# A change to a kernel

A Trainium2 kernel in Tile for eight cores. Each change is traced through the code before it is run; then its result is given, and at the end why.

## The inputs

From the reference program:

~~~python
D_MODEL = 1024
BATCH = 1
SEQ = 512
DEPTH = 2
SSM_WIDTH = D_MODEL // 2
SSM_GROUP = 16
SSM_GROUPS = SSM_WIDTH // SSM_GROUP
SSM_STATE = 64
SSM_DT_MIN = 1e-3
SSM_DT_MAX = 1e-1
RET_HEADS = 4
RET_QK_DIM = D_MODEL // 16
RET_V_DIM = 2 * RET_QK_DIM
RET_QK_WIDTH = RET_HEADS * RET_QK_DIM
RET_V_WIDTH = RET_HEADS * RET_V_DIM
RET_CHUNK = 128
RET_THETA = 10000.0
ATT_HEADS = 8
ATT_HEAD_DIM = 64
ATT_WIDTH = ATT_HEADS * ATT_HEAD_DIM
MOBA_BLOCK = 256
MOBA_TOPK = 3
ATT_Q_CHUNK = 128
ROPE_THETA = 500000.0
ROPE_DIM = ATT_HEAD_DIM // 4
N_BRANCH = 3
FFN_HIDDEN = 2816
CONV_WIDTH = 3
NORM_EPS = 1e-6
NEG_INF = -1e30
IN_SPLITS = [SSM_WIDTH, RET_QK_WIDTH, RET_QK_WIDTH, RET_V_WIDTH, RET_V_WIDTH,
             ATT_WIDTH, ATT_WIDTH, ATT_WIDTH, N_BRANCH * D_MODEL]
N_IN = sum(IN_SPLITS)
kernel_name = "hybrid_s5_retention_moba_convffn"
~~~

The reference program's inputs, by name, type and shape, before any split over the cores:

~~~text
x: bfloat16 [1, 512, 1024]
norm1_g: bfloat16 [2, 1024]
w_in: bfloat16 [2, 1024, 6656]
ssm_lambda_re: bfloat16 [2, 32, 64]
ssm_lambda_im: bfloat16 [2, 32, 64]
ssm_log_dt: bfloat16 [2, 32]
ssm_b_re: bfloat16 [2, 32, 64, 16]
ssm_b_im: bfloat16 [2, 32, 64, 16]
ssm_c_re: bfloat16 [2, 32, 16, 64]
ssm_c_im: bfloat16 [2, 32, 16, 64]
ssm_d: bfloat16 [2, 512]
ssm_w_glu: bfloat16 [2, 512, 512]
ret_gn_g: bfloat16 [2, 512]
attn_qn_g: bfloat16 [2, 64]
attn_kn_g: bfloat16 [2, 64]
w_br_ssm: bfloat16 [2, 512, 1024]
w_br_ret: bfloat16 [2, 512, 1024]
w_br_att: bfloat16 [2, 512, 1024]
w_o: bfloat16 [2, 1024, 1024]
norm2_g: bfloat16 [2, 1024]
ffn_w_up: bfloat16 [2, 1024, 5632]
ffn_conv_w: bfloat16 [2, 3, 5632]
ffn_conv_b: bfloat16 [2, 5632]
ffn_w_down: bfloat16 [2, 2816, 1024]
~~~

## The kernel

This version passes the check below. Parts that the changes do not touch are left out, as marked.

~~~python
import contextlib
import math
import numpy as np
import ml_dtypes
import concourse.bass as bass
import concourse.tile as tile
from concourse import mybir
F32 = mybir.dt.float32
F16 = mybir.dt.float16
BF16 = mybir.dt.bfloat16
ALU = mybir.AluOpType
ACTF = mybir.ActivationFunctionType
AXX = mybir.AxisListType.X
D = 1024
L = 512
NL = 2
EPS = 1e-6
NCHUNK = 2
T = L // NCHUNK
TH = T // 2
NT = T // 128
CS = 8
NH = TH // CS
NN = T // CS
FT = [(0, 128), (128, 128), (256, 96)]
MAGIC = 1.5 * 2.0 ** 23
TAGS = {"E": "B", "O": "C", "F": "D", "G": "A"}
STAG = {"junk": "q1", "r1": "q1", "r2": "q2", "BSP": "fng", "fnr2": "fnr", "fkr2": "fkr"}
TWO = {"p", "pts", "pr", "dgp", "mx", "sm", "vm", "rsq", "fth", "fgb", "fa1"}
# ... lines 30 to 63 left out
            sin[b] = -np.sin(ang)
            perm[a, b] = 1.0
            perm[b, a] = 1.0
    decay = np.zeros((8, 128, L))
    m = np.arange(128)[:, None]
    c = np.arange(L)[None, :]
    for r in range(8):
        g = 1.0 - 2.0 ** (-5.0 - (r // 2))
        rel = c - m
        decay[r] = np.where(rel >= 0, np.exp(np.log(g) * np.maximum(rel, 0)), 0.0)
    mask = np.where(np.arange(128)[None, :] <= np.arange(128)[:, None], 0.0, -1e30)
    eye = np.eye(128)
    swap = np.zeros((128, 128))
    for p in range(64):
        swap[p, p + 64] = 1.0
        swap[p + 64, p] = 1.0
    gm = np.zeros((128, 4))
    for row in range(128):
        gm[row, (row % 64) // 16] = 1.0
    misc = np.zeros((128, 96), np.float32)
    misc[:, 0:9] = np.arange(9)[None, :]
    misc[:, 9:17] = np.arange(8)[None, :]
    misc[:, 17:25] = 8 * np.arange(8)[None, :]
    misc[:, 73:77] = gm
    misc[:64, 77] = -1.0
    misc[64:, 77] = 1.0
    misc[:64, 78] = 0.125
    misc[64:, 78] = 1.0
    misc[:64, 79] = 1.0
    misc[64:, 79] = 0.125
    f16 = np.concatenate([cos, sin, perm, eye, swap, -swap, 2.0 * eye], axis=1).astype(np.float16)
    b16 = np.concatenate([eye, mask], axis=1).astype(ml_dtypes.bfloat16)
    ident2 = np.concatenate([np.eye(64), np.eye(64)], axis=0)
    f32 = np.concatenate([eye, misc, ident2], axis=1).astype(np.float32)
    return f16, b16, f32, decay.astype(np.float32)
def kernel(tc, ins, outs):
    nc = tc.nc
    pid = nc.partition_id()
    Kernel(tc, nc, ins, outs, pid).run()
def weave(*gens):
    gens = list(gens)
    while gens:
        for g in list(gens):
            try:
                next(g)
            except StopIteration:
                gens.remove(g)
def steps(n, *gens):
    for _ in range(n):
        for g in gens:
            next(g, None)
class Kernel:
    def __init__(self, tc, nc, ins, outs, pid):
        self.tc, self.nc, self.ins, self.outs, self.pid = tc, nc, ins, outs, pid
    def run(self):
        tc = self.tc
        with (
            tc.sbuf_pool(name="const", bufs=1) as self.cp,
            tc.sbuf_pool(name="wts", bufs=1) as self.wp,
            tc.sbuf_pool(name="act", bufs=1) as self.ap,
            tc.sbuf_pool(name="tmp", bufs=2) as self.tp,
            tc.sbuf_pool(name="setup", bufs=1) as self.sup,
            tc.psum_pool(name="pmm", bufs=2) as self.pmm,
            tc.psum_pool(name="psc", bufs=2) as self.psc,
            tc.psum_pool(name="pst", bufs=1) as self.pst,
        ):
            self.body()
    def mm(self, ch, shape=(128, 512), dt=F32):
        return self.pmm.tile(list(shape), dt, name=f"mm{ch}", tag=f"mm{ch}")
    def sc(self, shape=(128, 512), dt=F32):
        return self.psc.tile(list(shape), dt, name="sc", tag="sc")
    def st(self, ch, shape=(128, 512), dt=F32):
        return self.pst.tile(list(shape), dt, name=f"st{ch}", tag=f"st{ch}")
    def tmp(self, tag, shape, dt=F32):
        return self.tp.tile(list(shape), dt, name=tag, tag=tag, bufs=1 if tag in ("rb0", "rb1") else (2 if tag in TWO else NCHUNK))
    def stmp(self, tag, shape, dt=F32):
        return self.sup.tile(list(shape), dt, name=tag, tag=STAG.get(tag, tag))
    def act(self, out, in_, func, **kw):
        return self.nc.scalar.activation(out, in_, func, **kw)
    def stt(self, out, in0, scalar, in1, op0, op1):
        return self.nc.vector.scalar_tensor_tensor(out, in0, scalar, in1, op0, op1)
    def tt(self, out, a, b, op, eng=None):
        return (eng or self.nc.vector).tensor_tensor(out, a, b, op)
    def ts(self, out, a, s1, s2, op0, op1=None, eng=None):
        if op1 is None:
            return (eng or self.nc.vector).tensor_scalar(out, a, s1, None, op0)
        return (eng or self.nc.vector).tensor_scalar(out, a, s1, s2, op0, op1)
    def body(self):
        nc, cp = self.nc, self.cp
        f16, b16, f32, decay = _tables()
        df16 = nc.inline_tensor(f16, name="cf16")
        self.df16 = df16
        db16 = nc.inline_tensor(b16, name="cb16")
        df32 = nc.inline_tensor(f32, name="cf32")
        ddec = nc.inline_tensor(decay, name="cdec")
        n16 = f16.shape[1]
        self.x0tok = []
        for ch in range(NCHUNK):
            self.x0tok.append(self.ap.tile([128, NT, D], BF16, name=f"x0tok{ch}", tag=f"evB{ch}"))
        self.cb = cp.tile([128, 256], BF16, name="cb")
        nc.scalar.dma_start(out=self.cb[:], in_=db16[:, :])
        self.c16 = cp.tile([128, n16], F16, name="c16")
        nc.scalar.dma_start(out=self.c16[:, 1024:n16], in_=df16[:, 1024:n16])
        self.load_x0(0)
        self.c32 = cp.tile([128, f32.shape[1]], F32, name="c32")
        self.x0own = cp.tile([128, 4, 128], BF16, name="x0own")
        self.decay = cp.tile([128, L], F32, name="decay")
        c = self.c16
        self.COS, self.SIN = c[:, 0:512], c[:, 512:1024]
        self.PERM, self.ID16 = c[:, 1024:1152], c[:, 1152:1280]
        self.SWAP, self.NSWAP, self.ID2 = c[:, 1280:1408], c[:, 1408:1536], c[:, 1536:1664]
        self.IDB, self.MASK = self.cb[:, 0:128], self.cb[:, 128:256]
        self.ID32 = self.c32[:, 0:128]
        m = self.c32[:, 128:224]
        self.KIDX, self.NIDX, self.GM = m[:, 0:9], m[:, 9:25], m[:, 73:77]
        self.SGN, self.GQK = m[:, 77:78], m[:, 78:80]
        self.IDD = self.c32[:, 224:288]
        self.ones = cp.tile([128, 1], BF16, name="ones")
        nc.vector.memset(self.ones[:], 1.0)
        self.nhalf = cp.tile([128, 8], F32, name="nhalf")
        nc.vector.memset(self.nhalf[:], -0.5)
        wp = self.wp
        self.GP = wp.tile([128, 9, 320], F16, name="GP")
        self.BSP = wp.tile([128, 576], F16, name="BSP")
        self.KB = wp.tile([128, 8, 128], F16, name="KB")
        self.GLU = wp.tile([128, 8, 128], BF16, name="glu")
        self.W = [dict() for _ in range(NL)]
        self.S = {}
        self.load_small()
        nc.scalar.dma_start(out=self.c32[:], in_=df32[:, :])
        self.load_proj(0, lambda: self.load_x0(1))
        nc.sync.dma_start(out=self.decay[:], in_=ddec[bass.ds(self.pid, 1)].rearrange("o p f -> (o p) f"))
        nc.sync.dma_start(
            out=self.x0own[:],
            in_=self.ins["x"][0].rearrange("(a p) d -> p a d", p=128)[:, :, bass.ds(self.pid * 128, 128)],
        )
        self.load_glu(0)
        self.load_mid(0)
        self.load_ffn(0)
        self.prep_vec()
        self.prep_x0(0)
        self.norm0(0)
        self.prep_x0(1)
        self.norm0(1)
        self.prep_vec2()
        self.prep_tab()
        self.prep_small(0)
        weave(self.proj_qkv(0, 0))
        self.prep_ssm(0)
        self.retgate(0, 0)
        weave(self.attention(0, 0), self.gates(0, 0), self.ssm(0, 0))
        weave(self.retention(0, 0), self.proj_qkv(0, 1))
        self.prep_res()
        self.prep_conv(0)
        f1 = self.layer(0)
        self.reduce(0, 0)
        self.hold()
        steps(1, f1)
        self.norm(1, 0, "F")
        self.hold()
        p = [self.ssm(1, 0), self.proj_qkv(1, 0)]
        steps(1, f1, *p)
        weave(f1)
        steps(2, *p)
        self.reduce(0, 1)
        self.hold()
        weave(*p)
        self.retgate(1, 0)
        a = self.attention(1, 0)
        steps(2, a)
        self.norm(1, 1, "F")
        self.hold()
        weave(a, self.gates(1, 0))
        weave(self.retention(1, 0), self.proj_qkv(1, 1))
        self.prep_conv(1)
        f1 = self.layer(1)
        self.reduce(1, 0)
        self.hold()
        weave(f1)
        self.reduce(1, 1)
        self.release()
    def layer(self, l):
        p = [self.ssm(l, 1), self.attention(l, 1)]
        g = self.gates(l, 1)
        self.glu(l, 0)
        self.hold()
        steps(2, *p)
        self.retgate(l, 1)
        steps(1, g)
        self.merge(l, 0)
        self.hold()
        steps(2, *p)
        steps(1, g)
        self.wo(l, 0)
        self.hold()
        if l == 0:
            self.load_proj(1)
        weave(*p)
        steps(2, g)
        self.norm(l, 0, "D")
        self.hold()
        f0 = self.ffn(l, 0)
        r = self.retention(l, 1)
        steps(2, r, g)
        steps(1, f0)
        weave(r)
        self.glu(l, 1)
        self.hold()
        if l == 0:
            self.prep_small(1)
            self.prep_ssm(1)
        steps(1, f0)
        self.merge(l, 1)
        self.hold()
        if l == 0:
            self.load_glu(1)
            self.load_mid(1)
        steps(1, f0)
        self.wo(l, 1)
        self.hold()
        weave(f0)
        self.norm(l, 1, "D")
        self.hold()
        if l == 0:
            self.load_ffn(1)
        f1 = self.ffn(l, 1)
        steps(1, f1)
        return f1
    def hold(self):
        self.release()
        self.held = contextlib.ExitStack()
        for e in (mybir.EngineType.PE, mybir.EngineType.DVE, mybir.EngineType.Activation):
            last = [i for i in self.nc.cur_bb.bb.instructions if i.engine == e][-1]
            self.held.enter_context(self.tc.issue_after(last))
    def release(self):
        if getattr(self, "held", None) is not None:
            self.held.close()
        self.held = None
    def phase1(self, l, ch):
        weave(self.ssm(l, ch), self.proj_qkv(l, ch))
        self.retgate(l, ch)
        weave(self.attention(l, ch), self.gates(l, ch))
        weave(self.retention(l, ch))
    def mid(self, l, ch):
        self.glu(l, ch)
        self.merge(l, ch)
        self.wo(l, ch)
    def load_x0(self, ch):
        for a in range(NT):
            r = (ch * NT + a) * 128
            eng = self.nc.scalar if a == 1 and ch == 0 else self.nc.sync
            eng.dma_start(out=self.x0tok[ch][:, a, :], in_=self.ins["x"][0][r : r + 128, :])
    def load_proj(self, l, after=None):
        nc, pid = self.nc, self.pid
        w = self.W[l]
        src = self.ins["w_in"][l].rearrange("(k p) c -> p k c", p=128)
        def seg(name, width, parts, eng=nc.sync):
            t = self.wp.tile([128, 8, width], BF16, name=f"{name}{l}", tag=name)
            for o, off, n in parts:
                eng.dma_start(out=t[:, :, o : o + n], in_=src[:, :, bass.ds(off, n)])
            w[name] = t
        hp = pid * 64
        hh = (pid // 2) * 64
        other = (pid // 2) * 256 + 64 - pid * 64
        seg("wq", 128, [(0, hp + 2048, 64), (64, hh + 512, 64)])
        seg("wk", 128, [(0, hp + 2560, 64), (64, hh + 768, 64)])
        seg("wv", 192, [(0, hp + 3072, 64), (64, hp + 1024, 64), (128, other + 1024, 64)])
        if after is not None:
            after()
            nc.sync.dma_start(out=self.c16[:, 0:1024], in_=self.df16[:, 0:1024])
        seg("wu", 64, [(0, hp, 64)])
        seg("wgr", 64, [(0, hp + 1536, 64)])
        seg("wgt", 384, [(b * 128, pid * 128 + 3584 + b * 1024, 128) for b in range(3)])
    def load_small(self):
        nc, pid, ins = self.nc, self.pid, self.ins
        wp = self.wp
        g, e = nc.gpsimd, nc.scalar
        pg = wp.tile([12, 128], BF16, name="pg")
        g.dma_start(out=pg[0:8, :], in_=ins["norm1_g"][0].rearrange("(k p) -> k p", p=128))
        pl = wp.tile([24, 128], BF16, name="pl")
        for i, nm in enumerate(("ssm_lambda_re", "ssm_lambda_im")):
            e.dma_start(out=pl[i * 8 : i * 8 + 8, 0:64], in_=ins[nm].rearrange("l g p -> (l g) p"))
        ldt = wp.tile([128, 2, 4], BF16, name="ldt")
        g.dma_start(out=ldt[:], in_=ins["ssm_log_dt"][:, :].partition_broadcast(128))
        for i, nm in enumerate(("ssm_d", "ret_gn_g", "attn_qn_g", "attn_kn_g")):
            g.dma_start(out=pl[16 + 2 * i : 18 + 2 * i, 0:64], in_=ins[nm][:, :])
        ba1 = wp.tile([128, 8, 16], BF16, name="ba1")
        ba2 = wp.tile([128, 8, 16], BF16, name="ba2")
        bre = ins["ssm_b_re"].rearrange("l g p h -> p (l g) h")
        bim = ins["ssm_b_im"].rearrange("l g p h -> p (l g) h")
        g.dma_start(out=ba1[0:64], in_=bre)
        g.dma_start(out=ba1[64:128], in_=bim)
        g.dma_start(out=ba2[0:64], in_=bim)
        g.dma_start(out=ba2[64:128], in_=bre)
        cn = wp.tile([64, 2, 2, 64], BF16, name="cn")
        g.dma_start(out=cn[:, :, 0, :], in_=ins["ssm_c_re"].rearrange("l g h p -> (g h) l p"))
        g.dma_start(out=cn[:, :, 1, :], in_=ins["ssm_c_im"].rearrange("l g h p -> (g h) l p"))
        g.dma_start(out=pg[8:10, :], in_=ins["norm2_g"][:, bass.ds(pid * 128, 128)])
        g.dma_start(out=pg[10:12, :], in_=ins["norm1_g"][:, bass.ds(pid * 128, 128)])
        g.memset(self.GP[:], 0.0)
        g.memset(self.BSP[:], 0.0)
        g.memset(self.KB[:], 0.0)
        g.memset(self.GLU[:], 0.0)
        cw = wp.tile([4, 2, 2, 352], BF16, name="cw")
        for h in range(2):
            sl = bass.ds(pid * 352 + h * 2816, 352)
            g.dma_start(out=cw[0:3, :, h, :], in_=ins["ffn_conv_w"].rearrange("l j c -> j l c")[:, :, sl])
            g.dma_start(out=cw[3:4, :, h, :], in_=ins["ffn_conv_b"][:, :].unsqueeze(0)[:, :, sl])
        self.P = dict(pg=pg, pl=pl, ldt=ldt, cn=cn, ba1=ba1, ba2=ba2, cw=cw)
    def load_glu(self, l):
        nc, ins, glu = self.nc, self.ins, self.GLU
        gsrc = ins["ssm_w_glu"][l].rearrange("(r p) c -> p r c", p=64)
        nc.sync.dma_start(out=glu[0:64, :, 0:64], in_=gsrc)
        nc.sync.dma_start(out=glu[64:128, :, 64:128], in_=gsrc)
    def load_mid(self, l):
        nc, pid, ins, wp = self.nc, self.pid, self.ins, self.wp
        w = self.W[l]
        wra = wp.tile([128, 8, 128], BF16, name=f"wra{l}", tag="wra")
        nc.sync.dma_start(out=wra[0:64], in_=ins["w_br_ret"][l].rearrange("(r p) c -> p r c", p=64))
        nc.sync.dma_start(out=wra[64:128], in_=ins["w_br_att"][l].rearrange("(r p) c -> p r c", p=64))
        ws = wp.tile([128, 8, 128], BF16, name=f"ws{l}", tag="ws")
        ssrc = ins["w_br_ssm"][l].rearrange("(r p) c -> p r c", p=64)
        nc.sync.dma_start(out=ws[0:64], in_=ssrc)
        nc.sync.dma_start(out=ws[64:128], in_=ssrc)
        wo = wp.tile([128, 8, 128], BF16, name=f"wo{l}", tag="wo")
        nc.sync.dma_start(out=wo[:], in_=ins["w_o"][l].rearrange("(r p) c -> p r c", p=128))
        w.update(glu=self.GLU, wra=wra, ws=ws, wo=wo)
    def load_ffn(self, l):
        nc, pid, ins, wp = self.nc, self.pid, self.ins, self.wp
        w = self.W[l]
        src = ins["ffn_w_up"][l].rearrange("(k p) c -> p k c", p=128)
        up = wp.tile([128, 8, 704], BF16, name=f"up{l}", tag="up")
        for h in range(2):
            for k in range(0, 8, 4):
                nc.sync.dma_start(
                    out=up[:, k : k + 4, h * 352 : h * 352 + 352],
                    in_=src[:, k : k + 4, bass.ds(pid * 352 + h * 2816, 352)],
                )
        dn = wp.tile([128, 3, 1024], BF16, name=f"dn{l}", tag="dn")
        for i, (o, n) in enumerate(FT):
            nc.sync.dma_start(out=dn[0:n, i, :], in_=ins["ffn_w_down"][l][o : o + n, :])
        w.update(up=up, dn=dn)
    def prep_vec(self):
        nc, wp = self.nc, self.wp
        ps = self.st(0, (128, 12), BF16)
        nc.tensor.transpose(ps[:, 0:8], self.P["pg"][0:8], self.IDB[0:8, 0:8])
        pg = wp.tile([128, 8], F32, name="pgc")
        nc.vector.tensor_copy(pg[:], ps[:, 0:8])
        self.pg = pg
    def prep_vec2(self):
        nc, wp, P = self.nc, self.wp, self.P
        pl = P["pl"]
        nc.vector.tensor_copy(pl[:, 64:128], pl[:, 0:64])
        ps = self.st(1, (128, 40), BF16)
        nc.tensor.transpose(ps[:, 0:24], pl[:], self.IDB[0:24, 0:24])
        nc.tensor.transpose(ps[:, 24:36], P["pg"][:], self.IDB[0:12, 0:12])
        pc = wp.tile([128, 36], F32, name="pc")
# ... lines 421 to 427 left out
    def prep_small(self, l):
        nc, wp = self.nc, self.wp
        w, pc = self.W[l], self.pc
        gq = wp.tile([128, 2], F32, name=f"gq{l}")
        nc.vector.tensor_copy(gq[:], self.GQK)
        self.tt(gq[0:64, 0:1], pc[0:64, 20 + l : 21 + l], self.GQK[0:64, 0:1], ALU.mult)
        self.tt(gq[0:64, 1:2], pc[0:64, 22 + l : 23 + l], self.GQK[0:64, 1:2], ALU.mult)
        for src, tn in ((self.COS, "rtc"), (self.SIN, "rts")):
            t = wp.tile([128, 2, L], F16, name=f"{tn}{l}", tag=tn)
            for i in range(2):
                self.ts(t[:, i, :], src, gq[:, i : i + 1], None, ALU.mult)
            w[tn] = t
    def prep_conv(self, l):
        nc, wp = self.nc, self.wp
        w = self.W[l]
        pcw = self.st(1, (128, 6, 4), BF16)
        cwc = wp.tile([128, 6, 4], F32, name=f"cwc{l}")
        for h in range(2):
            for i, (o, n) in enumerate(FT):
                nc.tensor.transpose(pcw[0:n, i * 2 + h, :], self.P["cw"][:, l, h, o : o + n], self.IDB[0:4, 0:4])
        nc.vector.tensor_copy(cwc[:, 0:4, :], pcw[:, 0:4, :])
        nc.vector.tensor_copy(cwc[0:96, 4:6, :], pcw[0:96, 4:6, :])
        w["cwc"] = cwc
        hb = wp.tile([128, 3], F32, name=f"hb{l}")
        for i, (o, n) in enumerate(FT):
            self.ts(hb[0:n, i : i + 1], cwc[0:n, 2 * i, 3:4], 0.5, None, ALU.mult)
        w["hb"] = hb
        dg = wp.tile([128, 6, 3, 128], F16, name=f"dg{l}", tag="dg")
        for i, (o, n) in enumerate(FT):
            for h in range(2):
                for j in range(3):
                    self.ts(dg[0:n, i * 2 + h, j, 0:n], self.ID16[0:n, 0:n], cwc[0:n, i * 2 + h, j : j + 1], None, ALU.mult, eng=nc.gpsimd)
        w["dg"] = dg
    def prep_x0(self, ch):
        nc = self.nc
        if ch == 0:
            self.ss0 = self.cp.tile([128, 4], F32, name="ss0")
# ... lines 465 to 470 left out
        o = self.ap.tile([128, 8, T], F16, name=f"x0T{ch}", tag=f"evD{ch}")
# ... lines 472 to 484 left out
    def prep_res(self):
        nc = self.nc
        for ch in range(NCHUNK):
            ps = self.mm(ch, (128, NT, 128), BF16)
            for a in range(NT):
                nc.tensor.transpose(ps[:, a, :], self.x0own[:, ch * NT + a, :], self.IDB)
            t = self.ap.tile([128, T], F32, name=f"xres0_{ch}", tag=f"xF{ch}")
            self.act(t[:], ps[:].rearrange("p a t -> p (a t)"), ACTF.Copy)
            self.xres.append(t)
# ... lines 494 to 506 left out
    def prep_tab(self):
# ... lines 508 to 540 left out
        COSN = wp.tile(bn, F32, name="COSN")
        SINN = wp.tile(bn, F32, name="SINN")
        bo = [128, 8, 8, 8]
        def lo(t):
            return t[:, 9:17].rearrange("p n g -> p g n").unsqueeze(2).to_broadcast(bo)
        def hi(t):
            return t[:, 17:25].rearrange("p n g -> p g n").unsqueeze(3).to_broadcast(bo)
        def v4(t):
            return t[:].rearrange("p g (a b) -> p g a b", b=8)
# ... lines 550 to 559 left out
        RHO = wp.tile(bn, F32, name="RHO")
        rho = wp.tile([128, 8], F32, name="rho")
        nc.vector.tensor_copy(rho[:], mag[:, 8, :])
        pool.tensor_copy(RHO[:], rho[:].unsqueeze(2).to_broadcast(bn))
        for ch in range(NCHUNK):
            pool.memset(RHO[:, :, ch * NN], 0.0)
        lr, li = wp.tile(bk, F32, name="lr"), wp.tile(bk, F32, name="li")
# ... lines 567 to 575 left out
        wr, wi = wp.tile([128, 8], F32, name="wr"), wp.tile([128, 8], F32, name="wi")
# ... lines 577 to 587 left out
        cn4 = wp.tile([64, 2, 2, 2, 64], BF16, name="cn4")
# ... lines 589 to 593 left out
        for l in range(NL):
            g = slice(4 * l, 4 * l + 4)
            self.W[l].update(
                COSN=COSN[:, g, :], SINN=SINN[:, g, :], RHO=RHO[:, g, :], rho=rho[:, g],
# ... lines 598 to 600 left out
    def prep_ssm(self, l):
        nc, wp = self.nc, self.wp
        w = self.W[l]
        tt, ts, stmp = self.tt, self.ts, self.stmp
        pool = nc.gpsimd
        lr, li = w["lr"], w["li"]
        GP, BSP, KB = self.GP, self.BSP, self.KB
        bs = [128, 4, 16]
        wrb, wib = w["wr"].unsqueeze(2).to_broadcast(bs), w["wi"].unsqueeze(2).to_broadcast(bs)
        BS, BS2 = stmp("BS", bs), stmp("BS2", bs)
        t1, t2 = stmp("bt1", bs), stmp("bt2", bs)
        tt(t1[:], w["ba1"], wrb, ALU.mult)
        tt(t2[:], w["ba2"], wib, ALU.mult)
        tt(BS[:], t1[:], t2[:], ALU.add)
        t3, t4 = stmp("bt3", bs), stmp("bt4", bs)
        tt(t3[:], w["ba2"], wrb, ALU.mult)
        tt(t4[:], w["ba1"], wib, ALU.mult)
        tt(BS2[:], t3[:], t4[:], ALU.subtract)
        b4 = [128, 8, 4, 16]
        q1, q2 = stmp("q1", b4), stmp("q2", b4)
        tt(q1[:], BS[:].unsqueeze(1).to_broadcast(b4), lr[:, 0:8, :].unsqueeze(3).to_broadcast(b4), ALU.mult)
        tt(q2[:], BS2[:].unsqueeze(1).to_broadcast(b4), li[:, 0:8, :].unsqueeze(3).to_broadcast(b4), ALU.mult)
        WS = stmp("WS", (128, 8, 2, 64), F16)
        f1, f2 = q1[:].rearrange("p k g h -> p k (g h)"), q2[:].rearrange("p k g h -> p k (g h)")
        tt(WS[:, :, 0, :], f1, f2, ALU.add)
        self.act(WS[:, :, 1, :], WS[:, :, 0, :], ACTF.Copy)
        psw = self.st(1, (128, 8, 128), F16)
        for k in range(8):
            nc.tensor.transpose(psw[:, k, :], WS[:, k].rearrange("p d c -> p (d c)"), self.ID16)
        wsf = stmp("wsf", (128, 8, 128), F16)
        self.act(wsf[:], psw[:], ACTF.Copy)
        WT = wp.tile([128, 4, 8, 128], F16, name=f"WT{l}", tag="WT")
        for g in range(4):
            ts(WT[:, g], wsf[:], self.GM[:, g : g + 1], None, ALU.mult)
        w["WT"] = WT
        psn = self.st(1, (128, 128), BF16)
        for i in range(2):
            nc.tensor.transpose(psn[:, i * 64 : i * 64 + 64], w["cn4"][:, i].rearrange("q a p -> q (a p)"), self.IDB[0:64, 0:64])
        ca = stmp("ca", (128, 2, 4, 16))
        nc.vector.tensor_copy(ca[:].rearrange("p a g h -> p (a g h)"), psn[:])
        c4 = [128, 9, 4, 16]
        r1, r2 = stmp("r1", c4), stmp("r2", c4)
        tt(r1[:], ca[:, 0].unsqueeze(1).to_broadcast(c4), lr.unsqueeze(3).to_broadcast(c4), ALU.mult)
        tt(r2[:], ca[:, 1].unsqueeze(1).to_broadcast(c4), li.unsqueeze(3).to_broadcast(c4), ALU.mult)
        tt(GP[:].rearrange("p k (g c) -> p k g c", c=80)[:, :, :, 0:16], r1[:], r2[:], ALU.add)
        bv = BSP[:].rearrange("p (g c) -> p g c", c=144)
        for d in range(2):
            nc.vector.tensor_copy(bv[:, :, d * 64 : d * 64 + 16], BS[:])
        psk = self.st(1, (128, 8, 64))
        for g in range(4):
            nc.tensor.matmul(
                psk[:], BSP[:, g * 128 : g * 128 + 128], GP[:, 0:8, g * 64 : g * 64 + 64], start=(g == 0), stop=(g == 3)
            )
        k0 = stmp("k0", (128, 64))
        self.stt(k0[:], self.IDD, w["dcol"], psk[:, 0, :], ALU.mult, ALU.add)
        for h in range(2):
            r = slice(h * 64, h * 64 + 64)
            nc.vector.tensor_copy(KB[r, 0, r], k0[r, :])
            self.act(KB[r, 1:8, r], psk[r, 1:8, :], ACTF.Copy)
        w.update(GP=GP, KB=KB)
# ... lines 661 to 673 left out
    def bcast_rows(self, ps, col, rows, n=NT):
        for i in range(n):
            self.nc.tensor.matmul(
                ps[0:rows, i * 128 : i * 128 + 128],
                col[:, i : i + 1].to_broadcast([128, rows]),
                self.ID16,
                start=True,
                stop=True,
            )
    def norm_apply(self, ch, rcol, src):
        nc = self.nc
        ps = self.st(ch, (128, T))
        self.bcast_rows(ps, rcol, 128)
        rb = self.tmp(f"rb{ch}", (128, T), F16)
        self.act(rb[:], ps[:], ACTF.Copy)
        xn = self.ap.tile([128, 8, T], F16, name=f"xn{ch}", tag=f"xn{ch}")
        for k in range(0, 8, 2):
            self.tt(xn[:, k : k + 2, :], src(k), rb[:].unsqueeze(1).to_broadcast([128, 2, T]), ALU.mult)
        self.xn = getattr(self, "xn", {})
        self.xn[ch] = xn
    def norm0(self, ch):
        rc = self.tmp(f"rc{ch}", (128, NT), F16)
        self.rsqrt(rc[:], self.ss0[:, ch * NT : (ch + 1) * NT], 1.0 / D, NT)
        self.norm_apply(ch, rc, lambda k: self.x0T[ch][:, k : k + 2, :])
    def norm(self, l, ch, which):
        al = self.S[which, ch]
        st = self.tmp(f"nst{ch}", (128, NT))
        self.nc.vector.tensor_reduce(
            st[:], al[:, :, T : T + 2 * NT].bitcast(F32).rearrange("p r t -> p t r"), AXX, ALU.add
        )
        rc = self.tmp(f"rc{ch}", (128, NT), F16)
        self.rsqrt(rc[:], st[:], 1.0 / D, NT)
        self.norm_apply(ch, rc, lambda k: al[:, k : k + 2, 0:T])
    def exchange(self, key, ch, msg, shape, pattern, dt=F16, mode="repeat", raw=False):
        tc = self.tc
        after = getattr(self, "last", None)
        every = self.ap.tile(shape, dt, name=f"ev{key}{ch}", tag=f"ev{TAGS.get(key, key)}{ch}")
        with tc.collective(replica_groups=ALL8, shared_outs=[every[:]], sems=1, stream=f"s{ch}") as cc:
            (recv,) = cc.sems
            dst, src = every[:], msg
            if raw:
                dst, src = dst.bitcast(mybir.dt.uint16), src.bitcast(mybir.dt.uint16)
            with tc.issue_after(after) if after else contextlib.nullcontext():
                inc = cc.remote_dma_broadcast_einops(dst, src, remote_sem=recv, **{mode: pattern})
            self.last = [
                i for i in self.nc.cur_bb.bb.instructions
                if isinstance(i, mybir.InstRemoteDMABroadcastHostgenTriggerAnt)
            ][-1]
            cc.wait_inc(recv, inc, acquire=[every[:]])
        self.S[key, ch] = every
        return every
    def proj_u(self, l, ch):
        nc, w, xn = self.nc, self.W[l], self.xn[ch]
        ps = self.st(ch, (128, TH))
        for h in range(2):
            for k in range(8):
                nc.tensor.matmul(
                    ps[h * 64 : h * 64 + 64, :], w["wu"][:, k, :], xn[:, k, h * TH : (h + 1) * TH],
                    start=(k == 0), stop=(k == 7),
                )
        u = self.ap.tile([128, TH], F16, name=f"u{ch}", tag=f"u{ch}")
        self.act(u[:], ps[:], ACTF.Copy)
        self.S["u", ch] = u
    def ssm(self, l, ch):
        nc, w = self.nc, self.W[l]
        self.proj_u(l, ch)
        yield
        u = self.S["u", ch]
        nsl = slice(ch * NN, (ch + 1) * NN)
# ... lines 743 to 750 left out
        for h in range(2):
# ... lines 752 to 754 left out
            self.tt(sb[:, :, o], bp[h][:], w["SINN"][:, :, n], ALU.mult)
        yield
        zp = self.st(ch, (128, 4, NN))
        nc.tensor.matmul(zp[:], self.ID16, cb[:], start=True, stop=False)
        nc.tensor.matmul(zp[:], self.SWAP, sb[:], start=False, stop=True)
        z = self.ap.tile([128, 4, NN], F32, name=f"z{ch}", tag=f"z{ch}")
# ... lines 761 to 772 left out
            nc.vector.tensor_copy(rt[:], rhot)
            rhot = rt[:]
        nc.vector.tensor_tensor_scan(
            z[:].rearrange("p g n -> p (g n)"), rhot.rearrange("p g n -> p (g n)"),
            zin[:].rearrange("p g n -> p (g n)"), 0.0, ALU.mult, ALU.add,
        )
        self.S["z", ch] = z
        cz = self.tmp("cz", (128, 4, NN), F16)
        sz = self.tmp("sz", (128, 4, NN), F16)
        self.tt(cz[:], z[:], w["COSN"][:, :, nsl], ALU.mult)
        self.tt(sz[:], z[:], w["SINN"][:, :, nsl], ALU.mult)
        yield
        sp = self.st(ch, (128, 4, NN))
        nc.tensor.matmul(sp[:], self.ID16, cz[:], start=True, stop=False)
        nc.tensor.matmul(sp[:], self.NSWAP, sz[:], start=False, stop=True)
        Sp = self.ap.tile([128, 4, NN + 1], F16, name=f"Sp{ch}", tag=f"Sp{ch}")
        if ch > 0:
            nc.vector.tensor_copy(Sp[:, :, 0], self.S["Sp", ch - 1][:, :, NN])
        else:
            nc.vector.memset(Sp[:, :, 0], 0.0)
        self.act(Sp[:, :, 1 : NN + 1], sp[:], ACTF.Copy)
        self.S["Sp", ch] = Sp
        yield
        y = self.st(ch, (128, NH, 8))
        uv = u[:].rearrange("p (n j) -> p n j", j=8)
        for t in range(8):
            nc.tensor.matmul(y[:, :, t:8], w["KB"][:, t, :], uv[:, :, 0 : 8 - t], start=(t == 0), stop=False, skip_group_check=True)
        for j in range(8):
            for g in range(4):
                for h in range(2):
                    nc.tensor.matmul(
                        y[h * 64 : h * 64 + 64, :, j],
                        w["GP"][:, j + 1, g * 64 : g * 64 + 64],
                        Sp[:, g, h * NH : (h + 1) * NH],
                        start=False, stop=(j == 7 and g == 3), skip_group_check=True,
                    )
        yf = y[:].rearrange("p n j -> p (n j)")
        x2 = self.tmp("x2", (128, TH))
        self.act(x2[:], yf, ACTF.Square)
        xh = self.tmp("xh", (128, TH))
        self.act(xh[:], yf, ACTF.Copy, scale=0.5)
        c1 = math.sqrt(2.0 / math.pi)
        inner = self.tmp("inner", (128, TH))
        self.ts(inner[:], x2[:], 2.0 * c1 * 0.044715, 2.0 * c1, ALU.mult, ALU.add)
        self.tt(inner[:], inner[:], xh[:], ALU.mult)
        th = self.tmp("x2", (128, TH))
        self.act(th[:], inner[:], ACTF.Tanh)
        yg = self.ap.tile([128, TH], F16, name=f"yg{ch}", tag=f"yg{ch}")
        self.stt(yg[:], th[:], 1.0, xh[:], ALU.add, ALU.mult)
        self.S["yg", ch] = yg
        self.exchange("A", ch, yg[:], [128, 8, TH], "R p f -> S p R f")
    def proj_qkv(self, l, ch):
        nc, w, xn = self.nc, self.W[l], self.xn[ch]
        S = self.S
        ps = self.mm(ch, (128, 2, T))
        for i, nm in enumerate(("q", "k")):
            for k in range(8):
                nc.tensor.matmul(ps[:, i, :], w["w" + nm][:, k, :], xn[:, k, :], start=(k == 0), stop=(k == 7))
        sq = self.tmp("sqqk", (64, 2, T), BF16)
        self.act(sq[:], ps[0:64], ACTF.Square)
        raw = self.tmp("rawqk", (128, 2, T), F16)
        self.act(raw[:], ps[:], ACTF.Copy)
        yield
        ssq = self.st(ch, (128, 2, NT))
        for i in range(2):
            for a in range(NT):
                nc.tensor.matmul(ssq[:, i, a : a + 1], sq[:, i, a * 128 : a * 128 + 128], self.ones[0:64, :], start=True, stop=True)
        rq = self.tmp("rq", (128, 2, NT), F16)
        self.rsqrt(rq[:].rearrange("p a t -> p (a t)"), ssq[:].rearrange("p a t -> p (a t)"), 1.0 / 64, 2 * NT)
        tsl = slice(ch * T, (ch + 1) * T)
        cc = self.tmp("rcqk", (128, 2, T), F16)
        ss = self.tmp("rsqk", (128, 2, T), F16)
        self.tt(cc[:], raw[:], w["rtc"][:, :, tsl], ALU.mult)
        self.tt(ss[:], raw[:], w["rts"][:, :, tsl], ALU.mult)
        v = self.ap.tile([128, NT, 192], F16, name=f"v{ch}", tag=f"v{ch}")
        ps = self.mm(ch, (128, NT, 192))
        for a in range(NT):
            for k in range(8):
                nc.tensor.matmul(ps[:, a, :], xn[:, k, a * 128 : a * 128 + 128], w["wv"][:, k, :], start=(k == 0), stop=(k == 7))
        nm = self.tmp("vm", (128, NT))
        nc.vector.tensor_reduce(nm[:], ps[:, :, 64:192], AXX, ALU.add, negate=True)
        self.ts(nm[:], nm[:], 1.0 / 128, None, ALU.mult)
        self.act(v[:, :, 0:64], ps[:, :, 0:64], ACTF.Copy)
        self.tt(v[:, :, 64:192], ps[:, :, 64:192], nm[:].unsqueeze(2).to_broadcast([128, NT, 128]), ALU.add)
        S["v", ch] = v
        yield
        po = self.mm(ch, (128, 2, T))
        nc.tensor.matmul(po[:], self.ID16, cc[:], start=True, stop=False)
        nc.tensor.matmul(po[:], self.PERM, ss[:], start=False, stop=True)
        pb = self.st(ch, (64, 2 * T))
        self.bcast_rows(pb, rq[:].rearrange("p a t -> p (a t)"), 64, 2 * NT)
        rb = self.tmp("rbq", (64, 2, T), F16)
        self.act(rb[:].rearrange("p a t -> p (a t)"), pb[:], ACTF.Copy)
        o = self.ap.tile([128, 2, T], F16, name=f"qk{ch}", tag=f"qk{ch}")
        self.tt(o[0:64], po[0:64], rb[:], ALU.mult)
        self.act(o[64:128], po[64:128], ACTF.Copy)
        S["qT", ch], S["kT", ch] = o[:, 0, :], o[:, 1, :]
        S["b1", ch] = self.ap.tile([128, T], F16, name=f"b1{ch}", tag=f"b1{ch}")
    def attention(self, l, ch):
        nc, S = self.nc, self.S
        yp = self.mm(ch, (128, T))
        for i in range(NT):
            gi = ch * NT + i
            nk = gi + 1
            sp = self.sc((128, nk, 128))
            for c2 in range(ch + 1):
                n = NT if c2 < ch else i + 1
                last = c2 == ch
                nc.tensor.matmul(
                    sp[:, c2 * NT : c2 * NT + n, :].rearrange("p a t -> p (a t)"),
                    S["qT", ch][0:64, i * 128 : i * 128 + 128],
                    S["kT", c2][0:64, 0 : n * 128],
                    start=(c2 == 0), stop=False, skip_group_check=True,
                )
            nc.tensor.matmul(sp[:, gi, :], self.IDB, self.MASK, start=False, stop=True, skip_group_check=True)
            spf = sp[:].rearrange("p a t -> p (a t)")
            yield
            mx = self.tmp("mx", (128, 1))
            nc.vector.tensor_reduce(mx[:], spf, AXX, ALU.max, negate=True)
            p = self.tmp("p", (128, 4, 128), F16)
            sm = self.tmp("sm", (128, 1))
            self.act(p[:, 0:nk, :].rearrange("p a t -> p (a t)"), spf, ACTF.Exp, bias=mx[:], accum_out=sm[:])
            nc.vector.reciprocal(sm[:], sm[:])
            dg = self.tmp("dgp", (128, 128), F16)
            self.ts(dg[:], self.ID2, sm[:], None, ALU.mult)
            yield
            pt = self.sc((128, 4, 128))
            for m in range(nk):
                nc.tensor.matmul(pt[:, m, :], p[:, m, :], dg[:], start=True, stop=True)
            pts = self.tmp("pts", (128, 4, 128), F16)
            if i % 2:
                self.act(pts[:, 0:nk, :], pt[:, 0:nk, :], ACTF.Copy)
            else:
                nc.vector.tensor_copy(pts[:, 0:nk, :], pt[:, 0:nk, :])
            for m in range(nk):
                nc.tensor.matmul(
                    yp[64:128, i * 128 : i * 128 + 128], S["v", m // NT][:, m % NT, 0:64], pts[:, m, :],
                    start=(m == 0), stop=(m == nk - 1),
                )
        self.act(S["b1", ch][64:128, :], yp[64:128, :], ACTF.Copy)
    def retgate(self, l, ch):
        nc, w, xn = self.nc, self.W[l], self.xn[ch]
        ps = self.mm(ch, (64, T))
        for k in range(8):
            nc.tensor.matmul(ps[:], w["wgr"][:, k, :], xn[:, k, :], start=(k == 0), stop=(k == 7))
        th = self.tmp("grt", (64, T), F16)
        self.act(th[:], ps[:], ACTF.Tanh, scale=0.5)
        gs = self.tmp("gs", (64, T), F16)
        self.stt(gs[:], th[:], 1.0, ps[:], ALU.add, ALU.mult)
        self.S["gs", ch] = gs
    def retention(self, l, ch):
        nc, S, w = self.nc, self.S, self.W[l]
        gs = S["gs", ch]
        op = self.mm(ch, (128, T))
        nkt = (ch + 1) * NT
        for m in range(nkt):
            off = max(0, m - ch * NT) * 128
            n = T - off
            sp = self.sc((128, n))
            nc.tensor.matmul(
                sp[:], S["kT", m // NT][64:128, (m % NT) * 128 : (m % NT) * 128 + 128], S["qT", ch][64:128, off:T],
                start=True, stop=True,
            )
            yield
            d0 = ch * T + off - m * 128
            pr = self.tmp("pr", (128, T), F16)
            self.tt(pr[:, 0:n], sp[:], self.decay[:, d0 : d0 + n], ALU.mult)
            nc.tensor.matmul(
                op[:, off:T], S["v", m // NT][:, m % NT, 64:192], pr[:, 0:n],
                start=(m == 0), stop=(m == nkt - 1), skip_group_check=True,
            )
        yield
        sq = self.tmp("osq", (128, T), BF16)
        self.act(sq[:], op[:], ACTF.Square)
        ssq = self.st(ch, (128, NT))
        for a in range(NT):
            nc.tensor.matmul(ssq[:, a : a + 1], sq[:, a * 128 : a * 128 + 128], self.ones[:], start=True, stop=True)
        t1 = self.tmp("ret1", (64, T))
        self.stt(t1[:], op[0:64, :], w["gn"][0:64, :], gs[:], ALU.mult, ALU.mult)
        rc = self.tmp("orc", (128, NT), F16)
        self.rsqrt(rc[:], ssq[:], 1.0 / 128, NT)
        pb = self.st(ch, (64, T))
        self.bcast_rows(pb, rc, 64)
        self.tt(S["b1", ch][0:64, :], pb[:], t1[:], ALU.mult)
        self.exchange("B", ch, S["b1", ch][:], [128, 8, T], "R p f -> S p R f")
    def gates(self, l, ch):
        nc, w, xn = self.nc, self.W[l], self.xn[ch]
        tg = self.ap.tile([128, 3, T], F16, name=f"tg{ch}", tag=f"tg{ch}")
        for b0, n in ((1, 2), (0, 1)):
            ps = self.mm(ch, (128, n, T))
            for b in range(n):
                for k in range(8):
                    c = (b0 + b) * 128
                    nc.tensor.matmul(ps[:, b, :], w["wgt"][:, k, c : c + 128], xn[:, k, :], start=(k == 0), stop=(k == 7))
                yield
            self.act(tg[:, b0 : b0 + n, :], ps[:], ACTF.Tanh, scale=0.5)
        self.S["tg", ch] = tg
    def glu(self, l, ch):
        nc, w, S = self.nc, self.W[l], self.S
        ps = self.st(ch, (128, TH))
        for r in range(8):
            nc.tensor.matmul(ps[:], w["glu"][:, r, :], S["A", ch][:, r, :], start=(r == 0), stop=(r == 7))
        th = self.tmp("glt", (128, TH), F16)
        self.act(th[:], ps[:], ACTF.Tanh, scale=0.5)
        ys = self.ap.tile([128, TH], F16, name=f"ys{ch}", tag=f"ys{ch}")
        self.stt(ys[:], th[:], 1.0, S["yg", ch][:], ALU.add, ALU.mult)
        self.exchange("G", ch, ys[:], [128, 8, TH], "R p f -> S p R f")
    def merge(self, l, ch):
        nc, w, S = self.nc, self.W[l], self.S
        tg = S["tg", ch]
        ms = []
        zr, za = self.mm(ch, (128, T)), self.mm(ch, (128, T))
        for r in range(8):
            nc.tensor.matmul(zr[:], w["wra"][0:64, r, :], S["B", ch][0:64, r, :], start=(r == 0), stop=(r == 7))
            nc.tensor.matmul(za[:], w["wra"][64:128, r, :], S["B", ch][64:128, r, :], start=(r == 0), stop=(r == 7))
        for b, z in ((1, zr), (2, za)):
            m = self.tmp(f"mg{b}", (128, T), F16)
            self.stt(m[:], tg[:, b, :], 1.0, z[:], ALU.add, ALU.mult)
            ms.append(m)
        s1 = self.tmp("mgs", (128, T), F16)
        self.tt(s1[:], ms[0][:], ms[1][:], ALU.add)
        zs = [self.mm(ch, (128, TH)), self.mm(ch, (128, TH))]
        for r in range(8):
            for h in range(2):
                p = slice(h * 64, h * 64 + 64)
                nc.tensor.matmul(zs[h][:], w["ws"][p, r, :], S["G", ch][p, r, :], start=(r == 0), stop=(r == 7))
        m0 = self.tmp("mg0", (128, T), F16)
        for h in range(2):
            o = slice(h * TH, (h + 1) * TH)
            self.stt(m0[:, o], tg[:, 0, o], 1.0, zs[h][:], ALU.add, ALU.mult)
        mo = self.ap.tile([128, T], F16, name=f"mo{ch}", tag=f"mo{ch}")
        self.tt(mo[:], s1[:], m0[:], ALU.add)
        self.exchange("C", ch, mo[:], [128, 8, T], "R p f -> S p R f")
    def residual_out(self, ch, ps, scale, g, key):
        nc = self.nc
        xr = self.xres[ch]
        xo = self.ap.tile([128, T], F32, name=f"x{key}{ch}", tag=f"x{key}{ch}")
        self.stt(xo[:], ps, scale, xr[:], ALU.mult, ALU.add)
        self.xres[ch] = xo
        if g is None:
            return
        msg = self.ap.tile([128, T + 2 * NT], F16, name=f"m{key}{ch}", tag=f"m{key}{ch}")
        sq = self.tmp("xsq", (128, T), BF16)
        self.act(sq[:], xo[:], ACTF.Square)
        self.ts(msg[:, 0:T], xo[:], g, None, ALU.mult)
        ssq = self.st(ch, (128, NT))
        for a in range(NT):
            nc.tensor.matmul(ssq[:, a : a + 1], sq[:, a * 128 : a * 128 + 128], self.ones[:], start=True, stop=True)
        nc.vector.tensor_copy(msg[:, T : T + 2 * NT].bitcast(F32), ssq[:])
        self.exchange(key, ch, msg[:], [128, 8, T + 2 * NT], "R p f -> S p R f", raw=True)
    def wo(self, l, ch):
        nc, w, S = self.nc, self.W[l], self.S
        ps = self.mm(ch, (128, T))
        for r in range(8):
            nc.tensor.matmul(ps[:], w["wo"][:, r, :], S["C", ch][:, r, :], start=(r == 0), stop=(r == 7))
        self.residual_out(ch, ps[:], 0.25, w["g2"], "D")
    def ffn(self, l, ch):
        nc, w, S, xn = self.nc, self.W[l], self.S, self.xn[ch]
        hr = self.ap.tile([128, 6, T + 2], F16, name=f"hr{ch}", tag=f"hr{ch}")
        if ch == 0:
            nc.gpsimd.memset(hr[:, :, 0:2], 0.0)
        else:
            pv = S["hr", ch - 1]
            nc.vector.tensor_copy(hr[:, 0:4, 0:2], pv[:, 0:4, T : T + 2])
            nc.vector.tensor_copy(hr[0:96, 4:6, 0:2], pv[0:96, 4:6, T : T + 2])
        S["hr", ch] = hr
        a = self.ap.tile([128, 3, T], F16, name=f"fa{ch}", tag=f"fa{ch}")
        for i, (o, n) in enumerate(FT):
            ps = self.mm(ch, (128, 2, T))
            for h in range(2):
                for k in range(8):
                    nc.tensor.matmul(
                        ps[0:n, h, :], w["up"][:, k, h * 352 + o : h * 352 + o + n], xn[:, k, :],
                        start=(k == 0), stop=(k == 7),
                    )
            nc.vector.tensor_copy(hr[0:n, 2 * i, 2 : T + 2], ps[0:n, 0, :])
            self.act(hr[0:n, 2 * i + 1, 2 : T + 2], ps[0:n, 1, :], ACTF.Copy)
            cp = self.st(ch, (128, 2, T))
            for h in range(2):
                for t in range(3):
                    nc.tensor.matmul(
                        cp[0:n, h, :], w["dg"][0:n, 2 * i + h, t, 0:n], hr[0:n, 2 * i + h, t : t + T],
                        start=(t == 0), stop=(t == 2),
                    )
            th = self.tmp("fth", (128, T), F16)
            self.act(th[0:n, :], cp[0:n, 0, :], ACTF.Tanh, scale=0.5, bias=w["hb"][0:n, i : i + 1])
            gb = self.tmp("fgb", (128, T), F16)
            self.act(gb[0:n, :], cp[0:n, 0, :], ACTF.Identity, scale=0.5, bias=w["hb"][0:n, i : i + 1])
            a1 = self.tmp("fa1", (128, T), F16)
            self.stt(a1[0:n, :], th[0:n, :], 1.0, gb[0:n, :], ALU.add, ALU.mult)
            self.stt(a[0:n, i, :], cp[0:n, 1, :], w["cwc"][0:n, 2 * i + 1, 3:4], a1[0:n, :], ALU.add, ALU.mult)
            yield
        me = self.ap.tile([128, 8, T], F16, name=f"me{ch}", tag=f"xn{ch}")
        for c in range(0, 8, 2):
            ps = self.mm(ch, (128, 2, T))
            for q in range(2):
                for i, (o, n) in enumerate(FT):
                    nc.tensor.matmul(
                        ps[:, q, :], w["dn"][0:n, i, (c + q) * 128 : (c + q) * 128 + 128], a[0:n, i, :],
                        start=(i == 0), stop=(i == 2),
                    )
            if (c // 2) % 2:
                nc.vector.tensor_copy(me[:, c : c + 2, :], ps[:])
            else:
                self.act(me[:, c : c + 2, :], ps[:], ACTF.Copy)
        self.exchange("E", ch, me[:], [128, 8, T], "R p S f -> S p R f", mode="rearrange")
    def reduce(self, l, ch):
        nc, w, S = self.nc, self.W[l], self.S
        ps = self.mm(ch, (128, T))
        for r in range(8):
            nc.tensor.matmul(ps[:], self.ID16, S["E", ch][:, r, :], start=(r == 0), stop=(r == 7))
        self.residual_out(ch, ps[:], 1.0, w["g1n"] if l + 1 < NL else None, "F")
        if l + 1 == NL:
            self.finish(ch)
    def finish(self, ch):
        nc = self.nc
        ps = self.mm(ch, (128, NT, 128))
        for a in range(NT):
            nc.tensor.transpose(ps[:, a, :], self.xres[ch][:, a * 128 : a * 128 + 128], self.ID32)
        om = self.ap.tile([128, NT, 128], BF16, name=f"om{ch}")
        nc.vector.tensor_copy(om[:], ps[:])
        oa = self.exchange("O", ch, om[:], [128, NT, 1024], "R p a c -> S p a (R c)", dt=BF16)
        dst = self.outs[0][0].rearrange("(q p) d -> p q d", p=128)[:, ch * NT : (ch + 1) * NT, :]
        nc.sync.dma_start(out=dst, in_=oa[:])
~~~

## The check

Each version is built for the chip and then run in the instruction-level simulator with its race detector on. The run must end, and the outputs must be finite and agree with the reference within bounds. A version can fail by a data race, a semaphore race, a deadlock, NaN or inf, wrong values, a read of memory that it has not written, or a refusal by the build. The simulator fills memory that was never written with NaN and refuses most reads of bytes that still belong to an earlier tile. Tile gives a tile its slot at its first write; tiles of one tag take their slots in the order in which the code first writes them, while other ready work may be reordered; a deadlock over slots is found when the kernel is built.

## Change 1, to the kernel above

~~~diff
--- before.py
+++ after.py
@@ -211,8 +211,8 @@
         weave(self.proj_qkv(0, 0))
         self.prep_ssm(0)
         self.retgate(0, 0)
-        weave(self.attention(0, 0), self.gates(0, 0), self.ssm(0, 0))
-        weave(self.retention(0, 0), self.proj_qkv(0, 1))
+        weave(self.attention(0, 0), self.retention(0, 0), self.ssm(0, 0), self.proj_qkv(0, 1))
+        weave(self.gates(0, 0))
         self.prep_res()
         self.prep_conv(0)
         f1 = self.layer(0)
@@ -233,8 +233,8 @@
         steps(2, a)
         self.norm(1, 1, "F")
         self.hold()
-        weave(a, self.gates(1, 0))
-        weave(self.retention(1, 0), self.proj_qkv(1, 1))
+        weave(a, self.retention(1, 0), self.proj_qkv(1, 1))
+        weave(self.gates(1, 0))
         self.prep_conv(1)
         f1 = self.layer(1)
         self.reduce(1, 0)
@@ -243,30 +243,26 @@
         self.reduce(1, 1)
         self.release()
     def layer(self, l):
-        p = [self.ssm(l, 1), self.attention(l, 1)]
-        g = self.gates(l, 1)
+        self.retgate(l, 1)
+        p = [self.ssm(l, 1), self.attention(l, 1), self.retention(l, 1)]
         self.glu(l, 0)
         self.hold()
         steps(2, *p)
-        self.retgate(l, 1)
-        steps(1, g)
         self.merge(l, 0)
         self.hold()
         steps(2, *p)
-        steps(1, g)
         self.wo(l, 0)
         self.hold()
         if l == 0:
             self.load_proj(1)
         weave(*p)
+        g = self.gates(l, 1)
         steps(2, g)
         self.norm(l, 0, "D")
         self.hold()
         f0 = self.ffn(l, 0)
-        r = self.retention(l, 1)
-        steps(2, r, g)
+        weave(g)
         steps(1, f0)
-        weave(r)
         self.glu(l, 1)
         self.hold()
         if l == 0:
~~~

### Trace

1. The hunks in order.
 - run(), layer 0: `weave(self.attention(0, 0), self.retention(0, 0), self.ssm(0, 0), self.proj_qkv(0, 1))`, then gates(0, 0) alone. Touches tags sc, mm0, mm1, st0, st1, tiles b1_0, gs, tg0, and exchanges A,0 and B,0.
 - run(), layer 1: `weave(a, self.retention(1, 0), self.proj_qkv(1, 1))`, then gates(1, 0). Same tags and b1_0.
 - layer(): retgate(l, 1) moves to the top; retention(l, 1) joins `p`; gates(l, 1) is created after `weave(*p)` and finished by `weave(g)`. Touches mm1, sc, st1, b1_1, gs, xn1, wgt, exchange B,1.

2. First weave, yields counted. `weave` calls next once per generator per round, in list order. Attention has two yields per i, and NT = 256/128 = 2, so 4 yields; its fifth next runs to the end. Retention has one yield per m with `nkt = (ch + 1) * NT` = 2, and one more after the loop, so 3 yields; its fourth next runs to the end. ssm prints four yields with some lines left out. proj_qkv has two.

3. Rounds by hand for chunk 0 of layer 0.
 - Round 1: attention writes sp for i=0; retention writes sp for m=0; ssm runs proj_u; proj_qkv(0,1) runs its q and k matmuls.
 - Round 2: attention does the softmax of i=0; retention does pr for m=0, the first write of op, and sp for m=1.
 - Round 3: attention writes pt, pts and yp columns 0:128, then sp for i=1; retention does pr for m=1 and the second op matmul, then stops at its last yield.
 - Round 4: attention does the softmax of i=1 and stops at its fourth yield; retention runs osq, ssq, pb, `self.tt(S["b1", ch][0:64, :], ...)` and the exchange, then ends.
 - Round 5: attention writes pt, pts and yp columns 128:256, then `self.act(S["b1", ch][64:128, :], yp[64:128, :], ACTF.Copy)`.

4. Question: who has written the message of exchange B,0 when it is emitted? The line is `self.exchange("B", ch, S["b1", ch][:], [128, 8, T], ...)`, and it takes all 128 partitions of b1. Rows 0:64 come from retention a few lines above. Rows 64:128 have one writer, attention's last line, which is traced in round 5, after the exchange of round 4. S["b1", 0] was made in proj_qkv(0, 0) by `self.ap.tile(...)` without a write. Tag b1_0 has no earlier tile in this program, since layer 0 comes first. So the broadcast reads 64 partitions of 256 F16 elements that nothing has written.

5. Could reordering rescue it? Dependencies follow traced order. The round 4 read comes before the round 5 write, so that pair is write-after-read: the copy has to wait for the read, never the reverse. No edge sends attention's copy ahead of the trigger. In the old order, attention was exhausted in one weave before the retention weave began, which put the write first. The fault is certain: the bytes sent are the fill for never-written memory. They would then be used by merge(0, 0) as `S["B", ch][64:128, r, :]` in the za matmul.

6. The same question at the other two places.
 - Layer 1, chunk 0: `steps(2, a)` runs two of attention's nexts beforehand, so `weave(a, ...)` finishes attention in its round 3, while retention's exchange is in round 4. The copy is traced first.
 - Chunk 1, in layer(): retention has nkt = 4, so 5 yields and six nexts; attention still takes five. Both receive 2 + 2 steps and then the weave: attention ends in the weave's first round (next 5), retention in its second (next 6). The order holds there.

7. sc slots, 2. Can the two users block each other? In traced order, attention keeps at most one sc tile alive at a time (sp is consumed by Exp before pt is written, pt by the pts copy before the next sp), and retention keeps one. Round 3 of step 3: pt takes a free slot, sp for i=1 is traced after the pts copy. Two live tiles fit two slots. The left-out ssm lines that make `bp` may take slots from sc, st or mm; their tag is not visible, so nothing rests on it.

8. mm slots. Chunk 0: op (mm0, from round 2) and yp (mm0, from round 3) occupy both slots until attention and retention finish. proj_qkv(0, 1) uses mm1, and gates(0, 0) now starts after the weave, so no printed line asks for a third mm0 slot. Chunk 1: op and yp share mm1 from step 3; merge(l, 0) and wo(l, 0) use mm0; gates(l, 1) begins after `weave(*p)`. Nothing visible forms a cycle.

9. Holds. At the hold after merge(l, 0), r1 of sc and op of mm1 are live. No printed instruction traced before that hold waits for either slot, since sc holds one live tile and mm1 one. At the hold after norm(l, 0, "D"), gates' ps sits in one mm1 slot and its tanh comes in `weave(g)`; nothing before the hold is queued for mm1. No wait crosses backwards.

10. st1 and st0 are single slots. Retention's ssq is consumed by rsqrt before pb is written, and ssm's printed st tiles are each used up before its next yield. No st tile visibly survives a yield.

11. wgt. load_proj(1) writes wgt1 in traced order before gates(0, 1) reads `w["wgt"]` of W[0]. A tile's release depends on all its accessors, so that DMA waits for gates; gates needs none of load_proj(1). xn1: gates reads self.xn[1] at its first next, before norm(l, 1, "D") replaces it. tg1 is written by `weave(g)`, ahead of merge(l, 1). retgate(l, 1) at the top reads wgr before load_proj(1), and gs has two buffers. These reads have their writers.

12. Exchange order. Exchange B,0 now precedes A,0 (retention ends in round 4, ssm's final segment is later), identically on every core; evB0's former owner x0tok0 belongs to prep_x0(0), traced earlier. This reordering gives no visible fault.

13. Weighing. One fault is certain on every schedule and met early in layer 0: exchange B,0 reads rows 64:128 of b1 before attention(0, 0) writes them. It will show as a read of never-written memory; the NaN fill travelling to za is the same fault seen later, so a NaN report is the nearest alternative. No deadlock or race is established on the printed lines. The forecast is failure by the unwritten read.

Verdict before the run: it reads memory that it has not written, or goes out of bounds (chance of passing: 4 in 100).

### Result

The version read memory that it had not written, or went out of bounds.

~~~text
concourse.bass_interp.WorkerFailure: Worker process crashed during simulation: 3 (exit code 1), 6 (exit code 1)
Worker 3 raised RuntimeError: Attempt to read data for sbuf tensor b10_512 (id: 105) accessed memory that's partially uninitialized
(The other workers' errors are in this exception's `raised`, and on stderr.)
~~~

## Trying a fix

Step 4 found this fault. The message's `b10` is `b1{ch}` with ch 0, the source of exchange B,0, and "partially uninitialized" fits its unwritten rows 64:128. The 512 likely only tells allocations apart, as the id 105 does; workers 3 and 6 are two cores.

~~~diff
--- before.py
+++ after.py
@@ -212,5 +212,7 @@
         self.prep_ssm(0)
         self.retgate(0, 0)
-        weave(self.attention(0, 0), self.retention(0, 0), self.ssm(0, 0), self.proj_qkv(0, 1))
+        a = self.attention(0, 0)
+        steps(2, a)
+        weave(a, self.retention(0, 0), self.ssm(0, 0), self.proj_qkv(0, 1))
         weave(self.gates(0, 0))
         self.prep_res()
~~~

Attention now ends in round 3 of the weave and retention's exchange comes in round 4, as in layer 1, so both halves of b1 are written first. Chunk 1 already keeps that order. The risk is slots: yp and op hold both mm0 slots while ssm's left-out `bp` may want one, but neither needs ssm to finish. A fault hidden so far in the moved gates or retention of `layer` weighs more. Chance of passing: 77 in 100.

The patched version passed the check.

The run confirms that two nexts of attention ahead of the weave close the fault; the patched version was not run on a chip. It cures the fault by putting the last write before the send. It gives up weaving those two nexts with the other generators in layer 0. The order still rests on yield counts, with one round to spare. That `bp` may want an mm0 slot was a guess at left-out lines.

## Why change 1 failed

The rule comes from the code and the run: the read by a push such as exchange B,0 must follow, in traced order, the write of every byte it covers. The exchange is a push that reads the sender's own b1, and its rows have two writers in two generators. Before the change, the weave holding attention ran out before retention's began, so the copy into rows 64:128 always came first.

On the chip the result would be wrong too (not run): peers would receive whatever SBUF held in rows 64:128, and merge multiplies it into za.

The trace in hindsight. Step 4 decided it, resting on the rounds of step 3; recounting gives the same nexts.

Two wordings are false. Step 5, "the bytes sent are the fill for never-written memory": the simulator refused the read, so the run did not get as far as sending. Step 9, "r1 of sc": r1 is a setup tile of prep_ssm; the live sc tile there is retention's sp for m=1. Neither touches the finding.

Step 6's two other places recount correctly, and the patched version leaves them as they were. Its pass answers, for that version, the slot, hold and wgt doubts of steps 7 to 11. Steps 7 and 10 touched parts of ssm that are left out; step 12's order does not rest on them, since the four printed yields already put the end of ssm after round 4.

To carry over. When generators that fill different partitions of one message are woven together, count each one's nexts for every chunk and place the send after the last writer, because the generator that ends last can change with the chunk.
